# A change to a kernel

A Trainium2 kernel in raw Bass. Each change is traced through the code before it is run; then its result is given, and at the end why.

## The inputs

From the reference program:

~~~python
D_MODEL = 1024
BATCH = 1
SEQ = 256
DEPTH = 1
CHUNK = 64
Q_BLOCK = 128
SB_HEADS = 8
SB_HEAD_DIM = 64
SB_WIDTH = SB_HEADS * SB_HEAD_DIM
RW_HEADS = 8
RW_HEAD_DIM = 64
RW_WIDTH = RW_HEADS * RW_HEAD_DIM
W_LORA = 64
A_LORA = 64
G_LORA = 128
GN_EPS = RW_HEAD_DIM * 1e-5
N_BRANCH = 2
SB_COLS = 3 * SB_WIDTH
RW_COLS = 3 * RW_WIDTH + W_LORA + A_LORA + G_LORA
GATE_COLS = N_BRANCH * D_MODEL
IN_COLS = SB_COLS + RW_COLS + GATE_COLS
D_FF = ((8 * D_MODEL + 3 * 256 - 1) // (3 * 256)) * 256
RMS_EPS = 1e-6
D_MIX = D_MODEL
POOL_WIDTH = D_MIX // 4
POOL_WINDOWS = (2, 4, 8, 16)
N_POOL_GROUPS = len(POOL_WINDOWS)
POOL_GROUP_DIM = POOL_WIDTH // N_POOL_GROUPS
SSD_WIDTH = D_MIX - POOL_WIDTH
SSD_HEAD_DIM = 64
SSD_HEADS = SSD_WIDTH // SSD_HEAD_DIM
SSD_GROUPS = 4
SSD_HEADS_PER_GROUP = SSD_HEADS // SSD_GROUPS
SSD_STATE = 128
SSD_CONV = 4
SSD_CHUNK = 128
SSD_CONV_DIM = SSD_WIDTH + 2 * SSD_GROUPS * SSD_STATE
N_EXPERT_GROUPS = 4
EXPERTS_PER_GROUP = 8
TOP_K = 2
def setup_inputs(seed=0):
    out = dict(first_inputs(seed))
    for name, value in second_inputs(seed + 1).items():
        if name != "x":
            out[name + "_2"] = value
    return out
def setup_inputs(seed=0):
    import zlib
    import numpy as np
    out = dict(_drawn_inputs(seed))
    spreads = {}
    factors = {'lnx_b': 3.911, 'conv_b_2': 3.17, 'b_group_2': 8.0, 'b_router_2': 4.998, 'd_skip_2': 3.068}
    for name, (base, spread) in spreads.items():
        noise = np.random.default_rng([zlib.crc32(name.encode()), seed]).standard_normal(out[name].shape)
        drawn = base * np.exp(spread * noise) if base else spread * noise
        out[name] = __import__('jax').numpy.asarray(drawn.astype(out[name].dtype))
    for name, factor in factors.items():
        out[name] = (out[name] * factor).astype(out[name].dtype)
    return out
~~~

## The kernel

This version passes the check below. Parts that the changes do not touch are left out, as marked.

~~~python
import numpy as np
import concourse.bass as bass
from concourse import mybir
from contextlib import ExitStack
F32 = mybir.dt.float32
F32R = mybir.dt.float32r
U8 = mybir.dt.uint8
I32 = mybir.dt.int32
ALU = mybir.AluOpType
ACT = mybir.ActivationFunctionType
AX = mybir.AxisListType
P = 128
SEQ = 256
NT = SEQ // P
D = 1024
KD = D // P
# ... lines 17 to 41 left out
EF = 512
KE = EF // P
BIG = 1e30
SLOT = 4096
CAP = 64
# ... lines 47 to 59 left out
CONST, NCONST = const_layout()
# ... lines 61 to 63 left out
    same = (i // CH) == (j // CH)
# ... lines 65 to 112 left out
PAR = [
# ... lines 114 to 120 left out
    for rows in PAR:
# ... lines 122 to 129 left out
def plan_banks():
    o = [("par", 0)] + [("hT", 0, kk) for kk in range(4)]
    for mm in RW_ORDER:
# ... lines 133 to 139 left out
    for mm in range(2):
# ... lines 141 to 143 left out
    both = [(i, q) for i in range(NT) for q in range(2)]
# ... lines 145 to 182 left out
ADA_LATE = (6, 7, 8, 9)
# ... lines 184 to 186 left out
NORM1, RW, PROJ, PREP, TOKENS, WKV, GATES, MERGE, POST1, FFN, DOWN, PROJ2, CONV, SCAN, MIXED, MOE = range(16)
BUFFERS = [
# ... lines 189 to 211 left out
    ("mgh", KD * SEQ, MERGE, POST1), ("sil", 2 * SEQ, FFN, FFN), ("dno", NT * D, DOWN, DOWN),
    ("xn2", NT * D, DOWN, PROJ2),
    ("u", NT * POOL, PROJ2, SCAN), ("sz", NT * SSD, PROJ2, MIXED), ("xraw", MX * SEQ, PROJ2, CONV),
    ("xs", MX * SEQ, PROJ2, SCAN), ("band", GRP * (SEQ + P), PROJ2, CONV), ("wp", P, PROJ2, SCAN),
    ("dif", 2 * SEQ, CONV, SCAN), ("dt", 32, CONV, SCAN), ("dtmp", 32, CONV, SCAN), ("da", 32, CONV, SCAN),
    ("acs", 48, CONV, SCAN), ("ea", 32, CONV, SCAN),
# ... lines 218 to 228 stand in the diff
PLACED = {
    "xn0": 0, "kr": 0, "hrw2": 0, "hi0": 0, "mixT": 0, "sa": 0, "ac": 1024, "first_junk": 2048, "qk": 2048,
    "gm": 2048, "xde": 2048, "ew13_1": 2048, "dec": 2816, "az": 4096, "hrw1": 4096, "hi1": 4096, "xtok": 5888,
    "psi": 6144, "ew13_0": 6144, "rz": 7168, "yo": 7424, "dd": 7680, "fT": 8192, "hrw0": 8192, "hh3": 8192,
    "mgh": 8192, "xs": 8192, "xx": 8704, "phi": 9728, "v": 10240, "gates1": 10240, "ew2_3": 10240, "up": 10752,
    "npost": 11264, "xraw": 11776, "xc": 11776, "rT": 12288, "ktok": 12288, "gates2": 12288, "ew2_1": 12288,
    "vT": 13312, "ddT": 13312, "mo": 13312, "hl3": 13312, "orwh": 13312, "cbm": 13312, "fh": 13824, "zb": 14336,
    "hl0": 14336, "st": 14336, "ew2_2": 14336, "btk": 15104, "osbh": 15360, "band": 15360, "wua": 16384, "b": 16384,
    "y": 16384, "ys": 16384, "rt": 16384, "lora": 16896, "hh2": 16896, "onew": 16896, "gT": 17408, "posq": 17408,
    "oneT": 17472, "gate": 17728, "lg": 17792, "dif": 17920, "xn3": 17920, "gup": 18432, "kh": 18432,
# ... lines 239 to 246 stand in the diff
def place(limit):
    at = {name: (PLACED[name], PLACED[name] + w) for name, w, _, _ in BUFFERS}
    for a, _, first, last in BUFFERS:
        for b, _, f, l in BUFFERS:
# ... lines 251 to 255 left out
def build(nc, A, out):
    BANK = plan_banks()
    ctx = ExitStack()
    with ctx:
        sems = {}
        def S(name):
            if name not in sems:
                sems[name] = ctx.enter_context(nc.semaphore(name))
            return sems[name]
        start = {}
        def sb(name, shape, dt=F32):
            start[name] = -(-nc.sbuf_base // 32) * 32
            return ctx.enter_context(nc.sbuf_tensor(name, shape, dt))
        def rounded(name, shape, buffer, words=0):
            return nc.alloc_sbuf_tensor_at(name, [P] + shape, F32R, offset=start[buffer] + 4 * words)
        con = sb("con", [P, NCONST])
# ... lines 272 to 277 left out
        ring = sb("ring", [P, RING, SLOT])
        words = nc.sbuf_bytes_remaining // 4 - 16
        arena = sb("arena", [P, words])
        where = place(words)
        bank = [ctx.enter_context(nc.psum_tensor(f"bank{b}", [P, 512], F32)) for b in range(8)]
# ... lines 283 to 302 left out
        def B(name, *dims):
            a, b = where[name]
            ap = arena[:, a:b]
            if len(dims) == 1:
                return ap.rearrange("p (a b) -> p a b", a=dims[0])
            if len(dims) == 2:
                return ap.rearrange("p (a b c) -> p a b c", a=dims[0], b=dims[1])
            if len(dims) == 3:
# ... lines 311 to 317 stand in the diff
            ("rT", 4), ("lora", 2), ("a", 4), ("lw", 4), ("kk", 4), ("cum", 4), ("qk", 8), ("v", NT)))
        nmr = B("nmr")
        kr = B("kr", PAIRS, NT, 2)
        az, rz = B("az", HEADS), B("rz", HEADS)
        vp, zb = B("vp", NT, HEADS), B("zb", NT, HEADS)
        btok, ktok = B("btok", NT), B("ktok", NT)
        modp = {c: (junk[:, 512 * (c % 2):512 * (c % 2) + 512] if c in ADA_LATE else B("modp", 2)[:, c % 2])
                for c in ADA_EARLY + ADA_LATE}
        gm, dd, ddT, xx, up, tk = (B(n, NT, HEADS) for n in ("gm", "dd", "ddT", "xx", "up", "tk"))
# ... lines 327 to 336 left out
        hT_lo, ring_lo = rounded("h_low", [KD, SEQ], "hT"), rounded("ring_low", [RING, SLOT], "ring")
        merged_hi = rounded("merged_high", [KD, SEQ], "arena", where["mgh"][0])
        merged_lo = [rounded(f"merged_low{n}", [4, SEQ], "arena", where[f"gates{n}"][0]) for n in range(2)]
        u, sz, xraw, xs, band = B("u", NT), B("sz", NT), B("xraw", MX), B("xs", MX), B("band", GRP)
        wp, dif = B("wp", 2), B("dif", 2)
        dtr, dtmp, da = (B(n, NT)[:, :, 0:SH] for n in ("dt", "dtmp", "da"))
# ... lines 343 to 351 stand in the diff
        one, oneT = rounded("one_r", [NT, 2 * P], "arena", where["one"][0]), rounded("one_turned", [SEQ], "arena", where["oneT"][0])
        x_hi, x_lo = (rounded(n, [NT, D], "arena", where[b][0]) for n, b in (("x_high", "xh"), ("x_low", "xn3")))
        y_hi = [rounded(f"y_high{n}", [512], "arena", where[b][0] + EF)[:, :] for n, b in enumerate(("sa", "ac"))]
        a = CONST["gram_mask"][0]
        y_out = con[:, a:a + D].rearrange("p (n c) -> p n c", n=2)
        y_lo = rounded("y_low", [2, 512], "con", a)
# ... lines 358 to 383 left out
        for c, last in enumerate((("qk", 1), ("qk", 3), ("v", 1))):
# ... lines 385 to 395 left out
        stream("sb_out", [(0, cols(A["w_sb_out"][0], 0, D))], ("sem", "sb_used", 1))
# ... lines 397 to 425 left out
        for n, (key, parts, last) in enumerate(W):
# ... lines 427 to 458 left out
            else:
                filled(eng, last)
        WHOLE_NORM = {0: 1, 1: 2, 2: 3, 6: 4}
# ... lines 462 to 467 stand in the diff
                for two in ([base[:, n * SLOT:(n + 1) * SLOT] for n in range(2)], [B(f"ew13_{n}") for n in range(2)])]
# ... lines 469 to 474 stand in the diff
        out_tok = out[0].rearrange("(i p) d -> p i d", p=P)
        block = ctx.enter_context(nc.Block())
        @block.sync
        def _(sp):
            sp.dma_start(xres[:, :, :], x_tok).then_inc(S("x_in"), 16)
            def parameters(t):
                a = 0
                for name, r in PAR[t]:
                    src = A[name].rearrange("x y z -> (x y z)") if len(A[name].shape) == 3 else \
                        A[name].rearrange("x y -> (x y)")
                    sp.dma_start(parrow[a:a + r, t, :], src.rearrange("(r c) -> r c", c=P)).then_inc(S(f"par_in{t}"), 16)
                    a += r
            parameters(0)
            sp.dma_start(con[:, 0:P], A["consts"][:, 0:P]).then_inc(S("ident_in"), 16)
            freed_by = {}
            def bcast(dst, src, n):
                return sp.dma_start(dst, src.partition_broadcast(P)).then_inc(S(n), 16)
            for n, (key, parts, last) in enumerate(W):
                r = n % RING
                if n == 2:
                    sp.dma_start(con[:, P:NCONST], A["consts"][:, P:NCONST]).then_inc(S("con_in"), 16)
                    for t in range(1, NPAR):
                        parameters(t)
                if n == 3:
                    sp.dma_start(wua[0:64, :], A["w_up"][0]).then_inc(S("small_in"), 16)
                    sp.dma_start(wua[64:128, :], A["a_up"][0]).then_inc(S("small_in"), 16)
                    sp.dma_start(gup[:, :], A["g_up"][0]).then_inc(S("small_in"), 16)
                    sp.dma_start(B("lvlf"), A["levels"]).then_inc(S("lvl_in"), 16)
                if key == ("ada", 3):
                    bcast(dtb, A["dt_bias_2"][0], "router_in")
                    sp.dma_start(wgr[:, :, 0:EG], A["w_group_2"][0].rearrange("(p k) c -> p k c", p=P)).then_inc(S("router_in"), 16)
                    sp.dma_start(wgr[:, :, EG:36], A["w_router_2"][0].rearrange("(p k) c -> p k c", p=P)).then_inc(S("router_in"), 16)
# ... lines 507 to 512 left out
                for c0, src in parts:
                    k, w = src.shape[1], src.shape[2]
                    dst = ring[:, r, c0:c0 + k * w].rearrange("p (k c) -> p k c", k=k)
                    if key in PACED:
                        for q in range(4):
                            if q:
                                filled(sp, PACED[key][q - 1])
                            sp.dma_start(dst[:, 2 * q:2 * q + 2, :], src[:, 2 * q:2 * q + 2, :]).then_inc(slot_full[r], 16)
                    else:
                        sp.dma_start(dst, src).then_inc(slot_full[r], 16)
                if key == ("ada", 0):
                    sp.wait_ge(S("bk_bar"), 1)
                    bcast(g1, A["b_ada_2"][0, 2 * D:3 * D], "gate_in")
                    bcast(g2, A["b_ada_2"][0, 5 * D:6 * D], "gate_in")
# ... lines 527 to 537 stand in the diff
                             w2_d[:, bass.ds(e, 1), 2 * c:2 * c + 2, :].rearrange("p e k c -> p (e k) c")
                             ).then_inc(w2_full[q][c], 16)
            sp.wait_ge(S("gms"), NT)
            drained(sp, ("pm",))
            for x in (1, 0):
                if x == 0:
                    for c in range(KE // 2):
                        for y in range(2):
                            load_w2(1, 1, c, y)
# ... lines 547 to 574 stand in the diff
                        sp.wait_ge(S("y_out"), 2 * i + n + 1)
                        sp.dma_start(out_tok[:, i, n * 512:(n + 1) * 512], xres[:, i, n * 512:(n + 1) * 512]).then_inc(S("stored"), 16)
            sp.wait_ge(S("stored"), 16 * 2 * NT)
        @block.tensor
        def _(pe):
# ... lines 580 to 646 left out
            def to_columns(t):
                rows = sum(r for _, r in PAR[t])
                pe.wait_ge(S(f"par_in{t}"), 16 * len(PAR[t]))
                ps = write(pe, ("par", t))
                nc.tensor.transpose(ps[:, 0:rows], parrow[0:rows, t, :], ident[0:rows, 0:rows]).then_inc(*full(("par", t)))
            def lora_out():
# ... lines 653 to 655 left out
                for j in range(2):
                    two = [write(pe, (key, j)) for key in ("lw", "la")]
                    for h in range(2):
                        for n in range(2):
# ... lines 660 to 662 left out
                            if h:
                                last.then_inc(*full((("lw", "la")[n], j)))
                pe.wait_ge(S("lora"), 2)
                for j in range(2):
# ... lines 667 to 670 left out
                    last.then_inc(*full(("lg", j)))
# ... lines 672 to 794 left out
            for j in range(2):
                gate_ps = write(pe, ("ga", j))
                for h in range(4 * j, 4 * j + 4, 2):
# ... lines 798 to 805 left out
                    two = [write(pe, ("l", h + e)) for e in range(2)]
# ... lines 807 to 829 left out
            both = [(i, q) for i in range(NT) for q in range(2)]
# ... lines 831 to 1168 left out
            for i in range(NT):
                pe.wait_ge(S("ys"), i + 1)
# ... lines 1171 to 1206 left out
            last.then_inc(*full(("rt",)))
# ... lines 1208 to 1218 left out
            keep_busy(bank[spare_bank], 2)
            for b in range(8):
                uses = max(t for bb, t in BANK.values() if bb == b) + 1
                pe.wait_ge(bank_free[b], uses)
# ... lines 1223 to 1229 stand in the diff
                for i in range(NT):
                    for n in range(2):
                        mm(bank[2 * i + n][:, 0:512], ident, xres[:, i, n * 512:(n + 1) * 512], start=True, stop=False,
                           skip_group_check=True)
            def gather(half, b0):
                for k in range(4 * half, 4 * half + 4):
# ... lines 1236 to 1240 left out
                    if k % 2:
                        last.then_inc(S("gathered"), 1)
            def both(b, x):
                return bank[b][x * CAP:(x + 1) * CAP, 0:512]
            def hidden(p, q, quads):
                pe.wait_ge(S("hg"), quads * 4)
                if not isinstance(p, int) or p > 0:
# ... lines 1248 to 1259 stand in the diff
                for f in range(KE):
                    last = nc.tensor.transpose(bank[6][:, f * P:(f + 1) * P], ac[:, 0, f * P:(f + 1) * P], ident)
                last.then_inc(S("turns"), 1)
            def turn_weights(q, quads):
                pe.wait_ge(S("onew"), quads)
                for i in range(NT):
                    last = nc.tensor.transpose(bank[7][:, i * P:(i + 1) * P], onew[:, i, q, :], ident)
                last.then_inc(S("w_turns"), 1)
            def expert_out(p, q, turn):
                pe.wait_ge(S("ac_turned"), p + 1)
                for c in range(KE // 2):
                    pe.wait_ge(w2_full[q][c], turn * 32 + 32)
# ... lines 1272 to 1278 stand in the diff
                    last.then_inc(S("w2_used"), 1)
            def combine(p):
                pe.wait_ge(S("y_low"), p * 2 + 2)
# ... lines 1282 to 1290 left out
            pe.wait_ge(S("one"), 1)
# ... lines 1292 to 1295 left out
            with pe.If(many < 1):
# ... lines 1297 to 1301 left out
                with pe.Fori(0, EP // 2 - 1) as it:
                    p = it * 2 + 1
                    hidden(p, 1, it + 1)
                    pe.wait_ge(S("one"), it + 2)
# ... lines 1306 to 1325 left out
                keep_busy(bank[6], 3)
                combine(EP - 1)
            with pe.Else():
                clear_sums()
                with pe.Fori(0, EP // 2) as two:
# ... lines 1331 to 1343 stand in the diff
                                for f in range(KE):
                                    last = nc.tensor.transpose(bank[4 + 2 * i][:, f * P:(f + 1) * P],
                                                               ac[:, i, f * P:(f + 1) * P], ident)
                                last.then_inc(S("turns"), 1)
                            for c in range(KE // 2):
                                pe.wait_ge(w2_full[q][c], two * 32 + 32)
                            for i in range(NT):
# ... lines 1351 to 1357 stand in the diff
                                    last.then_inc(*((S("w13_used"), 4) if i == 0 else (S("w2_used"), 2)))
        @block.scalar
        def _(act):
            A_ = nc.scalar.activation
            def bcast(dst, src, n):
                return act.dma_start(dst, src.partition_broadcast(P)).then_inc(S(n), 16)
# ... lines 1364 to 1395 left out
            def high_half(n, a):
# ... lines 1397 to 1402 left out
                A_(high_of(n)[:, f], ring[:, r, f], ACT.Copy).then_inc(S("high"), 1)
# ... lines 1404 to 1420 left out
            A_(hT_hi[0][:, :, :], hT[:, :, :], ACT.Copy).then_inc(S("h0_high"), 1)
# ... lines 1422 to 1429 left out
            for j in RW_ORDER:
# ... lines 1431 to 1441 left out
                elif j == 3:
# ... lines 1443 to 1449 left out
                    for jj in range(2):
                        ps = filled(act, ("lg", jj))
                        A_(gT[:, 2 * jj:2 * jj + 2, :].rearrange("p a b -> p (a b)"), ps[:, :], ACT.Copy).then_inc(*free(("lg", jj)))
# ... lines 1453 to 1464 left out
            A_(lw, lw, ACT.Exp, scale=DECAY).then_inc(S("e_exc"), 1)
# ... lines 1466 to 1485 left out
            def to_tokens(i):
                ps = filled(act, ("tok", i, 0))
                A_(zb[:, i, :, DH:P], ps[:, :].rearrange("p (h d) -> p h d", h=HEADS), ACT.Copy).then_inc(*free(("tok", i, 0)))
                ps = filled(act, ("tok", i, 1))
                A_(btok[:, i, :], ps[:, :], ACT.Copy).then_inc(*free(("tok", i, 1)))
# ... lines 1491 to 1500 left out
            def ada_rows(c):
                ps = filled(act, ("ad", c))
                dst, src = modp[c], ps[:, :]
                if c in SPREAD_CHUNKS:
                    dst, src = dst.rearrange("p (k q) -> p q k", k=KD), src.rearrange("p (q k) -> p q k", k=KD)
                A_(dst, src, ACT.Copy).then_inc(*free(("ad", c)))
            for p in range(PAIRS):
# ... lines 1508 to 1510 left out
                A_(osb[:, p, :], ps[:, 0:SEQ], ACT.Copy).then_inc(*free(("o", p)))
            both = [(i, q) for i in range(NT) for q in range(2)]
# ... lines 1513 to 1515 left out
            for lv in range(1, LEVELS):
                for i, q in both:
                    ps = filled(act, ("x", i, lv, q))
                    A_(xx[:, i, 4 * q:4 * q + 4, :], four(ps, CH), ACT.Copy).then_inc(*free(("x", i, lv, q)))
                ada_rows(ADA_EARLY[lv + 1])
            for i, q in both:
                ps = filled(act, ("w1", i, q))
                A_(zb[:, i, 4 * q:4 * q + 4, 0:DH], four(ps, CH), ACT.Copy).then_inc(*free(("w1", i, q)))
# ... lines 1524 to 1542 left out
            A_(osb_hi[:, :, :], osb, ACT.Copy).then_inc(S("osb_high"), 1)
# ... lines 1544 to 1553 left out
            A_(orw_hi[:, :, :], orw, ACT.Copy).then_inc(S("orw_high"), 1)
# ... lines 1555 to 1557 left out
            for dm in range(KD):
                act.wait_ge(S("merged"), dm + 1)
                A_(merged_hi[:, dm, :], gates[dm], ACT.Copy).then_inc(S("merged_high"), 1)
# ... lines 1561 to 1564 left out
            pre_norm(2, lambda i: act.wait_ge(S("x_new"), i + 1), junk)
# ... lines 1566 to 1570 left out
            for f in range(KF):
# ... lines 1572 to 1575 left out
                if f % 2:
                    drained(act, ("ff", f - 1))
                    drained(act, ("ff", f))
                    A_(fh[:, f - 1:f + 1, :], fT[:, f - 1:f + 1, :], ACT.Copy).then_inc(S("f_high"), 1)
# ... lines 1580 to 1583 left out
            def bank_square(i, half):
                ps = filled(act, ("dn", i, half))
                next_square()
                A_(junk[:, 0:512], ps[:, :], ACT.Square, accum_out=ss[3][:, 2 * i + half:2 * i + half + 1]).then_inc(S("sq"), 1)
            def tile_square(i):
                act.wait_ge(S("x_new"), 2 + i + 1)
                next_square()
                A_(junk, xres[:, i, :], ACT.Square, accum_out=ss[4][:, i:i + 1]).then_inc(S("sq"), 1)
            def tile_root(n, i):
                act.wait_ge(S("tile_ms"), 2 * i + (n - 3) + 1)
                A_(sd[n][:, i:i + 1], ms[n][:, i:i + 1], ACT.Sqrt).then_inc(S("tile_sd"), 1)
# ... lines 1595 to 1620 left out
            act.dma_start(band, A["bands"].rearrange("p (g t) -> p g t", g=GRP)).then_inc(S("pool_in"), 16)
            for g in range(GRP):
                act.dma_start(wp[64 * (g % 2):64 * (g % 2) + 64, g // 2, :], A["w_pool_2"][0, g]).then_inc(S("pool_in"), 16)
# ... lines 1624 to 1665 left out
            for i in range(NT):
                for a in range(2):
                    ps = filled(act, ("xt", i, a))
                    w = 512 if a == 0 else 256
                    A_(xtok[:, i, 512 * a:512 * a + w], ps[:, 0:w], ACT.Copy).then_inc(*free(("xt", i, a)))
            ps = filled(act, ("bt",))
            A_(btk, ps[:, :], ACT.Copy).then_inc(*free(("bt",)))
            ada_rows(7)
            for a in range(2):
                ps = filled(act, ("cst", a))
                A_(st[:, 384 * a:384 * a + 384], ps[:, 0:384], ACT.Copy).then_inc(*free(("cst", a)))
# ... lines 1677 to 1689 left out
            def last_root(i):
# ... lines 1691 to 1694 left out
                A_(sd[5][:, i:i + 1], ms[5][:, i:i + 1], ACT.Sqrt).then_inc(S("tile_sd"), 1)
# ... lines 1696 to 1703 left out
            def x_high(i):
                act.wait_ge(S("xn"), 6 + i + 1)
                A_(x_hi[:, i, :], xn[3][:, i, :], ACT.Copy).then_inc(S("x_high"), 1)
            last_root(0)
            x_high(0)
            act.wait_ge(S("mod_last"), 1)
            last_columns(0)
# ... lines 1711 to 1717 stand in the diff
            A_(rtb[1][:, 0:NT], rtb[1][:, 0:NT], ACT.Exp).then_inc(S("v_exp"), 1)
            act.wait_ge(S("crowded"), 1)
            many = act.value_load(crowded[0:1, 0:1])
            with act.If(many < 1):
                def gathered(t, half, b):
                    act.wait_ge(S("gathered"), t * 4 + (2 * half + 1))
                    for k2 in range(2):
                        k = 4 * half + k2
                        ins = A_(hg[:, k, :], bank[b][:, k2 * SEQ:(k2 + 1) * SEQ], ACT.Identity, bias=modc[:, 24 + k:25 + k],
                                 scale=modc[:, 32 + k:33 + k])
                    ins.then_inc(S("hg"), 1)
                def silu(p):
                    act.wait_ge(S("w13_used"), p * 4 + 4)
# ... lines 1731 to 1737 stand in the diff
                        A_(y_hi[n], y_out[:, n, :], ACT.Copy).then_inc(S("y_high"), 1)
                def pair(p):
                    silu(p)
                    turned(p)
# ... lines 1742 to 1745 left out
                with act.Fori(0, EP // 2 - 1) as it:
                    p = it * 2 + 1
                    silu(p)
                    gathered(it + 1, 0, 4)
                    turned(p)
# ... lines 1751 to 1758 stand in the diff
                            act.wait_ge(S("hidden"), it * 8 + (4 * x + 2 * i + 2))
# ... lines 1760 to 1766 stand in the diff
                act.wait_ge(S("summed"), i + 1)
                for n in range(2):
                    next_square()
                    A_(square_out[:, 0:512], bank[2 * i + n][:, :], ACT.Square, accum_out=ss[6][:, 2 * i + n:2 * i + n + 1]
# ... lines 1771 to 1774 left out
            act.dma_start(out_tok[:, 1, 512:D], xres[:, 1, 512:D]).then_inc(S("stored"), 16)
        @block.gpsimd
        def _(pool):
            pool.wait_ge(S("csil"), 1)
            nc.gpsimd.tensor_copy(cb, csil.unsqueeze(2).to_broadcast([P, KD, 32])).then_inc(S("cb"), 1)
# ... lines 1780 to 1805 left out
        def _(dve):
# ... lines 1807 to 1815 left out
            def inverse_root(n, halves):
# ... lines 1817 to 1823 left out
                V.tensor_scalar(ms[n][:, 0:NT], src, 1.0 / D, EPS, ALU.mult, ALU.add).then_inc(S("ms"), 1)
                dve.wait_ge(S("sd"), WHOLE_NORM[n])
                link(V.reciprocal(rstd[n][:, 0:NT], sd[n][:, 0:NT]))
            def pre_norm(n, s, spread=False):
                inverse_root(n, 1)
                for i in range(NT):
                    dst, src = xn[s][:, i, :], xres[:, i, :]
                    if spread:
                        dst, src = dst.rearrange("t (k p) -> t k p", k=KD), src.rearrange("t (p k) -> t k p", k=KD)
                    V.tensor_scalar(dst, src, rstd[n][:, i:i + 1], None, ALU.mult).then_inc(S("xn"), 1)
# ... lines 1834 to 1842 left out
            def transposed_low(s, scale, bias):
                for kk in range(4):
# ... lines 1845 to 1847 left out
                    two = slice(2 * kk, 2 * kk + 2)
# ... lines 1849 to 1896 left out
            for n, j in enumerate(RW_ORDER):
                ps = filled(dve, ("rw", j))
                dve.wait_ge(S("rw_own"), n + 1)
                for h in range(2):
                    m = 2 * j + h
                    dst = shifted(m)[:, 1:SEQ]
# ... lines 1903 to 1910 left out
                if j == 3:
# ... lines 1912 to 1918 left out
                    link(V.tensor_copy(lvl[:, :], B("lvlf")))
                    dve.wait_ge(S("con_in"), 16)
                    for jj in range(2):
                        drained(dve, ("lw", jj))
# ... lines 1923 to 1997 left out
            def ada_sum(c):
                ps = filled(dve, ("as", c))
                if c in SPREAD_CHUNKS:
                    o, k0 = 64 * (c % 2), 8 * (c // 2)
# ... lines 2002 to 2010 left out
            both = [(i, q) for i in range(NT) for q in range(2)]
# ... lines 2012 to 2154 left out
                dve.wait_ge(S("tile_sd"), 2 * i + 1)
# ... lines 2156 to 2160 left out
            def normed(i):
                dve.wait_ge(S("sq"), squares + 3 * i + 3)
                V.tensor_scalar(ms[4][:, i:i + 1], ss[4][:, i:i + 1], 1.0 / D, EPS, ALU.mult, ALU.add).then_inc(S("tile_ms"), 1)
                dve.wait_ge(S("tile_sd"), 2 * i + 2)
# ... lines 2165 to 2167 left out
            def tile_low(i, half):
                t = slice(i * P, (i + 1) * P)
                for c in (2 * half, 2 * half + 1):
# ... lines 2171 to 2178 left out
                    two = slice(2 * c, 2 * c + 2)
# ... lines 2180 to 2253 left out
            def skip_and_diagonal(i):
                link(V.tensor_tensor(by_head(ys[:, i]), by_head(xtok[:, i]), cast(dsk.unsqueeze(2), P, SH, DH), ALU.mult))
                for a in range(2):
# ... lines 2257 to 2259 left out
                    V.tensor_tensor(ys[:, i, f], ys[:, i, f], ps[:, 0:w], ALU.add).then_inc(*free(("yd", i, a)))
                for a in range(2):
                    drained(dve, ("yd", i, a))
            def gated_norm(i):
# ... lines 2264 to 2271 left out
                V.tensor_tensor(yg, yg, cast(gss[:, g].unsqueeze(2), P, GRP, GW), ALU.mult).then_inc(S("ys"), 1)
# ... lines 2273 to 2301 left out
            for i in range(NT):
                for n in range(2):
                    f = slice(512 * n, 512 * n + 512)
                    ps = filled(dve, ("mx", i, n))
                    V.tensor_tensor(gated, ps[:, :], g1[:, f], ALU.mult).then_inc(*free(("mx", i, n)))
# ... lines 2307 to 2323 left out
                V.tensor_scalar(ms[5][:, i:i + 1], ss[5][:, i:i + 1], 1.0 / D, EPS, ALU.mult, ALU.add).then_inc(S("tile_ms"), 1)
                dve.wait_ge(S("tile_sd"), 2 * NT + i + 1)
                link(V.reciprocal(rstd[5][:, i:i + 1], sd[5][:, i:i + 1]))
                V.tensor_scalar(xn[3][:, i, :].rearrange("t (k p) -> t k p", k=KD), xres[:, i, :].rearrange("t (p k) -> t k p", k=KD),
# ... lines 2328 to 2334 stand in the diff
                            ALU.add).then_inc(*free(("rt",)))
            drained(dve, ("rt",))
            def first_max(hot, vals, best, rev, n, keep):
# ... lines 2338 to 2350 left out
            V.tensor_tensor(ex_g, lg[:, :, 0:EG], cast(best_g.unsqueeze(2), P, NT, EG), ALU.subtract).then_inc(S("g_shift"), 1)
# ... lines 2352 to 2383 left out
            V.tensor_tensor(one_flat, slot, of_quad(posq, 0), ALU.is_equal).then_inc(S("one"), 1)
            drained(dve, ("rk",))
            V.tensor_scalar(crowded[:, :], most, CAP + 0.5, None, ALU.is_gt).then_inc(S("crowded"), 1)
# ... lines 2387 to 2393 left out
            V.tensor_tensor(gate, hot1, cast(top.unsqueeze(2), P, NT, EXPERTS), ALU.mult).then_inc(S("gate"), 1)
            dve.wait_ge(S("gate"), 1)
# ... lines 2396 to 2403 left out
            with dve.If(many < 1):
                def choose(t):
                    dve.wait_ge(S("gathered"), t * 4)
                    dve.wait_ge(S("onew"), t)
                    V.tensor_tensor(one_flat, slot, of_quad(posq, t), ALU.is_equal).then_inc(S("one"), 1)
                def weigh(t):
                    dve.wait_ge(S("one"), t + 1)
                    if not isinstance(t, int) or t > 0:
                        dve.wait_ge(S("w_turns"), t * 2)
                    V.tensor_tensor(onew_flat, one_flat.bitcast(F32), of_quad(gateq, t), ALU.mult).then_inc(S("onew"), 1)
                def gathered(t, half, b):
                    dve.wait_ge(S("gathered"), t * 4 + (2 * half + 2))
# ... lines 2416 to 2420 left out
                def activate(p):
                    dve.wait_ge(S("sa"), p + 1)
                    V.tensor_tensor(by_row(ac[:, 0, :]), in_rows(sa[:, 0, :]), in_rows(bank[7][:, :]), ALU.mult).then_inc(S("ac"), 1)
                def weights_turned(p):
                    dve.wait_ge(S("w_turns"), p + 1)
                    V.tensor_reduce(slot_gate, bank[7][:, 0:SEQ], AX.X, ALU.add)
                    V.tensor_scalar(oneT[:, :], bank[7][:, 0:SEQ], 0.0, None, ALU.is_gt).then_inc(S("w_turned"), 1)
# ... lines 2428 to 2465 left out
            with dve.Else():
                with dve.Fori(0, EP) as it:
                    for x in range(2):
                        for i in range(NT):
                            dve.wait_ge(S("sa"), it * 4 + (2 * x + i + 1))
                            V.scalar_tensor_tensor(by_row(ac[:, i, :]), in_rows(sa[:, i, :]), gate[:, i, bass.ds(it * 2 + x, 1)],
                                                   in_rows(bank[5 + 2 * i][:, :]), ALU.mult, ALU.mult).then_inc(S("act_out"), 1)
                dve.wait_ge(S("w2_used"), 2 * EP)
                for i in range(NT):
                    for n in range(2):
                        f = slice(512 * n, 512 * n + 512)
                        V.tensor_tensor(gtmp, bank[2 * i + n][:, :], g2[:, f], ALU.mult).then_inc(S("scaled"), 1)
                        dve.wait_ge(S("scaled"), 4 * i + 2 * n + 1)
                        V.tensor_tensor(bank[2 * i + n][:, :], xres[:, i, f], gtmp, ALU.add).then_inc(S("scaled"), 1)
                        dve.wait_ge(S("scaled"), 4 * i + 2 * n + 2)
                V.memset(rs[0:1, 0:1], 0.0).then_inc(S("summed"), NT)
            dve.wait_ge(S("fin_in"), 16)
            for i in range(NT):
# ... lines 2484 to 2486 left out
                V.tensor_scalar(ms[6][:, i:i + 1], ms[6][:, i:i + 1], 1.0 / D, EPS, ALU.mult, ALU.add).then_inc(S("ms"), 1)
# ... lines 2488 to 2517 left out
~~~

## The check

Each version is built for the chip and then run in the instruction-level simulator with its race detector on. The run must end, and the outputs must be finite and agree with the reference within bounds. A version can fail by a data race, a semaphore race, a deadlock, NaN or inf, wrong values, a read of memory that it has not written, or a refusal by the build. The simulator fills memory that was never written with NaN and refuses most reads of bytes that still belong to an earlier tile.

## Change 1, to the kernel above

~~~diff
--- before.py
+++ after.py
@@ -218,11 +218,11 @@
     ("dec", NT * SH * P, SCAN, SCAN), ("cbm", NT * GRP * P, SCAN, SCAN), ("xtok", NT * SSD, SCAN, SCAN),
     ("btk", GRP * P, SCAN, SCAN), ("xc", NT * SSD, SCAN, SCAN), ("xde", SSD, SCAN, SCAN), ("st", SSD, SCAN, SCAN),
     ("yo", SSD, SCAN, SCAN), ("ys", NT * SSD, SCAN, MIXED), ("ysq", NT * SSD, SCAN, MIXED),
-    ("mixT", KD * SEQ, CONV, MIXED), ("gtmp", 512, MOE, MOE),
+    ("mixT", KD * SEQ, CONV, MIXED), ("ew13_2", SLOT // 2, MOE, MOE),
     ("xn3", NT * D, MIXED, MOE), *[(f"ew13_{n}", SLOT, MIXED, MOE) for n in range(2)],
     *[(f"ew2_{n}", SLOT // 2, MIXED, MOE) for n in range(4, 6)], ("sa", 2 * EF, MOE, MOE), ("ac", 2 * EF, MOE, MOE),
-    ("acT", 2 * EF, MOE, MOE), ("lg", NT * 36, MOE, MOE), ("rt", 8 * 64, MOE, MOE), ("gate", 64, MOE, MOE),
-    ("rs", 64, MOE, MOE), ("fin", D, MOE, MOE), ("posq", 64, MOE, MOE), ("gateq", 64, MOE, MOE),
+    ("acT", EF, MOE, MOE), ("lg", NT * 36, MOE, MOE), ("rt", 8 * 64, MOE, MOE), ("gate", 64, MOE, MOE),
+    ("rs", 64, MOE, MOE), ("posq", 64, MOE, MOE), ("gateq", 64, MOE, MOE),
     ("xh", NT * D, MOE, MOE), ("one", 4 * P, MOE, MOE), ("onew", 4 * P, MOE, MOE), ("oneT", SEQ, MOE, MOE),
     *[(f"ew2_{n}", SLOT // 2, MIXED, MOE) for n in range(4)],
 ]
@@ -239,8 +239,8 @@
     "gates3": 18432, "acs": 18432, "ea": 18480, "da": 18512, "dtmp": 18544, "dt": 18576, "parrow": 18944, "u": 18944,
     "vp": 19456, "hh0": 19456, "hi2": 19456, "ew2_5": 19968, "a": 21504, "btok": 21504, "ew2_0": 22016, "bh": 22528,
     "cum": 23552, "gates0": 23552, "hh1": 23552, "dno": 23552, "wp": 23552, "sz": 24064, "xh": 24064, "tmp": 24576,
-    "g1": 25600, "lw": 25600, "gtmp": 26112, "g2": 26624, "lvlf": 26624, "junk": 27648, "bon": 27648, "fin": 27648,
-    "osb": 28672, "kk": 28672, "fpost": 28672, "ysq": 28672, "one": 28672, "acT": 29184, "modp": 29696, "xn1": 29696,
+    "g1": 25600, "lw": 25600, "one": 26112, "g2": 26624, "lvlf": 26624, "junk": 27648, "bon": 27648, "ew13_2": 27648,
+    "osb": 28672, "kk": 28672, "fpost": 28672, "ysq": 28672, "acT": 29696, "modp": 29696, "xn1": 29696,
     "xn2": 29696, "ew2_4": 30208, "kT": 30720, "tk": 20480, "orw": 30720, "ry": 31232, "sil": 31744, "cb": 32256,
     "gateq": 32256, "rs": 32320, "nmr": 32512,
 }
@@ -311,7 +311,8 @@
                 return ap.rearrange("p (a b c d) -> p a b c d", a=dims[0], b=dims[1], c=dims[2])
             return ap
         junk, first_junk, parrow, cb = B("junk"), B("first_junk"), B("parrow", NPAR), B("cb", KD)
-        g1, g2, wua, gup, npost, fpost, fin = (B(n) for n in ("g1", "g2", "wua", "gup", "npost", "fpost", "fin"))
+        g1, g2, wua, gup, npost, fpost = (B(n) for n in ("g1", "g2", "wua", "gup", "npost", "fpost"))
+        fin = B("xh")[:, D:2 * D]
         xn = [B(f"xn{n}", NT) for n in range(4)]
         osb, gT, bon, tmp, bh, kh, kT, vT, bT = (B(n, 4) for n in ("osb", "gT", "bon", "tmp", "bh", "kh", "kT", "vT", "b"))
         rT, lora, aT, lw, kkT, cum, qk, vtok = (B(n, d) for n, d in (
@@ -343,9 +344,10 @@
         acs, ea = B("acs", 3), B("ea", 2)
         dec, cbm = B("dec", NT, SH), B("cbm", NT, GRP)
         xtok, btk, xc, xde, st, yo = B("xtok", NT), B("btk"), B("xc", NT), B("xde"), B("st"), B("yo")
-        ys, ysq, mixT, gtmp = B("ys", NT), B("ysq", NT), B("mixT", KD), B("gtmp")
+        ys, ysq, mixT, gtmp = B("ys", NT), B("ysq", NT), B("mixT", KD), B("xn3")[:, 2 * EF:3 * EF]
         gated, mixed_junk = B("ysq")[:, 0:512], B("ysq")[:, 512:512 + D]
-        sa, ac, acT = B("sa", NT), B("ac", NT), B("acT", NT, KE)
+        sa, ac = B("sa", NT), B("ac", NT)
+        acT = [B("acT", KE), B("xn3")[:, 0:EF].rearrange("p (f t) -> p f t", f=KE)]
         lg, gate, rs = B("lg", NT), B("gate", NT), B("rs")
         posq, gateq, onew, square_out = B("posq"), B("gateq"), B("onew", NT, 2), B("xh")[:, 0:D]
         hg = hT
@@ -462,6 +464,7 @@
         EP = EXPERTS // 2
         LEADING = 4
         w13_full = [S(f"w13_full{c}") for c in range(KD // 2)]
+        w13_head = [S(f"w13_head{q}") for q in range(2)]
         w2_full = [[S(f"w2_full{q}{c}") for c in range(KE // 2)] for q in range(2)]
         base = ring[:, :, :].rearrange("p r w -> p (r w)")
         w13s = [[x.rearrange("p (k c) -> p k c", k=4) for x in two]
@@ -469,6 +472,11 @@
         w2s = [[[base[:, 2 * SLOT + c * SLOT // 2:2 * SLOT + (c + 1) * SLOT // 2] for c in range(2)], [B(f"ew2_{4 + c}") for c in range(2)]],
                [[B(f"ew2_{2 * x + c}") for c in range(2)] for x in range(2)]]
         w2s = [[[c.rearrange("p (k c) -> p k c", k=2) for c in x] for x in q] for q in w2s]
+        head_odd = B("ew13_2", 2)
+        def w13_rows(odd, x, k0, k1):
+            if odd and x == 0 and k1 <= 2:
+                return head_odd[:, k0:k1, :]
+            return w13s[x][k0 // 4][:, k0 % 4:k0 % 4 + k1 - k0, :]
         w13_d = A["w13_2"][0].rearrange("e (p k) c -> p e k c", p=P)
         w2_d = A["w2_2"][0].rearrange("e (p k) c -> p e k c", p=P)
         x_tok = A["x"][0].rearrange("(i p) d -> p i d", p=P)
@@ -527,11 +535,13 @@
                     sp.dma_start(b_perm, A["b_ada_2"][0, 3 * D:5 * D].rearrange("(s p k) -> p s k", s=2, k=KD)
                                  ).then_inc(S("gate_in"), 16)
                 freed_by[r] = last
-            def load_w13(p, c, x):
-                e = p * 2 + x
-                sp.dma_start(w13s[x][c // 2][:, 2 * (c % 2):2 * (c % 2) + 2, :],
-                             w13_d[:, bass.ds(e, 1), 2 * c:2 * c + 2, :].rearrange("p e k c -> p (e k) c")
-                             ).then_inc(w13_full[c], 16)
+            def load_w13(p, c, x, odd, rows=(0, 2), landed=None):
+                e, (r0, r1) = p * 2 + x, rows
+                dst = w13_rows(odd, x, 2 * c + r0, 2 * c + r1)
+                if landed is None:
+                    landed = w13_head[odd] if (c, x) == (0, 0) else w13_full[c]
+                sp.dma_start(dst, w13_d[:, bass.ds(e, 1), 2 * c + r0:2 * c + r1, :].rearrange("p e k c -> p (e k) c")
+                             ).then_inc(landed, 16)
             def load_w2(p, q, c, x):
                 e = p * 2 + x
                 sp.dma_start(w2s[q][x][c],
@@ -547,28 +557,35 @@
                     for r in range(RING):
                         filled(sp, freed_by[r])
                 for c in range(KD // 2):
-                    load_w13(0, c, x)
+                    load_w13(0, c, x, 0)
                 for c in range(KE // 2):
                     load_w2(0, 0, c, x)
-            def next_w13(p):
+            sp.wait_ge(S("tile_sd"), 3 * NT)
+            load_w13(1, 0, 0, 1)
+            def next_w13(p, odd, prev, last=False):
                 for c in range(KD // 2):
+                    rows, both_x = (0, 2), ((1,) if c == 0 else (0, 1))
+                    if c == 0 and prev is not None:
+                        sp.wait_ge(S("w13_used"), prev * 4 + 1)
+                        load_w13(p + 1, 0, 0, odd)
                     sp.wait_ge(S("w13_used"), p * 4 + (c + 1))
-                    for x in range(2):
-                        load_w13(p + 1, c, x)
+                    for x in both_x:
+                        load_w13(p + 1, c, x, odd, rows)
             def next_w2(p, q, used):
                 for c in range(KE // 2):
                     sp.wait_ge(S("w2_used"), used + (c + 1))
                     for x in range(2):
                         load_w2(p + 2, q, c, x)
-            with sp.Fori(0, LEADING // 2) as it:
+            for p in range(LEADING):
+                next_w13(p, (p + 1) % 2, p - 1 if p else None)
+                next_w2(p, p % 2, 2 * p)
+            next_w13(LEADING, 1, LEADING - 1)
+            def next_two(it, last=False):
                 for q in range(2):
-                    next_w13(it * 2 + q)
-                    next_w2(it * 2 + q, q, it * 4 + 2 * q)
-            next_w13(LEADING)
+                    next_w13(it * 2 + (LEADING + 1 + q), q, it * 2 + (LEADING + q), last and q == 1)
+                    next_w2(it * 2 + (LEADING + q), q, it * 4 + 2 * (LEADING + q))
             with sp.Fori(0, EP // 2 - 1 - LEADING // 2) as it:
-                for q in range(2):
-                    next_w13(it * 2 + (LEADING + 1 + q))
-                    next_w2(it * 2 + (LEADING + q), q, it * 4 + 2 * (LEADING + q))
+                next_two(it)
             for i in range(NT):
                 for n in range(2):
                     if (i, n) != (1, 1):
@@ -1223,7 +1240,7 @@
             def clear_sums():
                 pe.wait_ge(S("zero"), 1)
                 for b in range(4):
-                    mm(bank[b][:, 0:512], rs[0:1, 0:1].to_broadcast([1, P]), gtmp[0:1, 0:512], start=True, stop=False,
+                    mm(bank[b][:, 0:512], rs[0:1, 0:1].to_broadcast([1, P]), con[0:1, 0:512], start=True, stop=False,
                        skip_group_check=True)
             def residual_sums():
                 pe.wait_ge(S("x_new"), 6)
@@ -1248,12 +1265,15 @@
                     pe.wait_ge(S("ac_turned"), p)
                     pe.wait_ge(S("w_turned"), p)
                 for c in range(KD // 2):
-                    pe.wait_ge(w13_full[c], p * 32 + 32)
+                    if c == 0:
+                        pe.wait_ge(w13_head[q], quads * 16)
+                    per = 16 if c == 0 else 32
+                    pe.wait_ge(w13_full[c], p * per + per)
                     for k in (2 * c, 2 * c + 1):
                         for half in range(2):
                             for x in range(2):
                                 last = mm(both(6 + half, x), hg[:, k, (2 * q + x) * CAP:(2 * q + x + 1) * CAP],
-                                          w13s[x][k // 4][:, k % 4, half * EF:(half + 1) * EF], start=(k == 0), stop=(k == KD - 1))
+                                          w13_rows(q, x, k, k + 1)[:, 0, half * EF:(half + 1) * EF], start=(k == 0), stop=(k == KD - 1))
                     last.then_inc(S("w13_used"), 1)
             def turn_ac(p):
                 pe.wait_ge(S("ac"), p + 1)
@@ -1272,7 +1292,7 @@
                     for n in range(2):
                         for f in (2 * c, 2 * c + 1):
                             for x in range(2):
-                                last = mm(both(4 + n, x), acT[:, 0, f, x * CAP:(x + 1) * CAP],
+                                last = mm(both(4 + n, x), acT[0][:, f, x * CAP:(x + 1) * CAP],
                                           w2s[q][x][f // 2][:, f % 2, n * 512:(n + 1) * 512], start=(f == 0), stop=(f == KE - 1))
                         if c == KE // 2 - 1 and n == 0:
                             last.then_inc(S("y_first"), 1)
@@ -1331,13 +1351,15 @@
                     for q in range(2):
                         it = two * 2 + q
                         for c in range(KD // 2):
-                            pe.wait_ge(w13_full[c], it * 32 + 32)
+                            per = 16 if c == 0 else 32
+                            pe.wait_ge(w13_full[c], it * per + per)
+                        pe.wait_ge(w13_head[q], two * 16 + 16)
                         for x in range(2):
                             for i in range(NT):
                                 for half in range(2):
                                     for k in range(KD):
                                         last = mm(bank[4 + 2 * i + half][:, 0:512], hT[:, k, i * P:(i + 1) * P],
-                                                  w13s[x][k // 4][:, k % 4, half * EF:(half + 1) * EF], start=(k == 0), stop=(k == KD - 1))
+                                                  w13_rows(q, x, k, k + 1)[:, 0, half * EF:(half + 1) * EF], start=(k == 0), stop=(k == KD - 1))
                                     last.then_inc(S("hidden"), 1)
                             for i in range(NT):
                                 pe.wait_ge(S("act_out"), it * 4 + (2 * x + i + 1))
@@ -1351,7 +1373,7 @@
                                 pe.wait_ge(S("turned"), it * 4 + (2 * x + i + 1))
                                 for n in range(2):
                                     for f in range(KE):
-                                        last = mm(bank[2 * i + n][:, 0:512], acT[:, i, f, :],
+                                        last = mm(bank[2 * i + n][:, 0:512], acT[i][:, f, :],
                                                   w2s[q][x][f // 2][:, f % 2, n * 512:(n + 1) * 512],
                                                   start=False, stop=False, skip_group_check=True)
                                 if x == 1:
@@ -1711,7 +1733,6 @@
             last_root(1)
             last_columns(1)
             x_high(1)
-            bcast(fin, A["final_norm_w"], "fin_in")
             act.wait_ge(S("g_shift"), 1)
             A_(rtb[0][:, 0:NT * EG], rtb[0][:, 0:NT * EG], ACT.Exp).then_inc(S("g_exp"), 1)
             act.wait_ge(S("v_gap"), 1)
@@ -1731,7 +1752,7 @@
                     A_(sa[:, 0, :], bank[6][:, :], ACT.Silu).then_inc(S("sa"), 1)
                 def turned(p):
                     act.wait_ge(S("turns"), p + 1)
-                    A_(acT[:, 0, :, :], bank[6][:, :].rearrange("p (f t) -> p f t", f=KE), ACT.Copy).then_inc(S("ac_turned"), 1)
+                    A_(acT[0][:, :, :], bank[6][:, :].rearrange("p (f t) -> p f t", f=KE), ACT.Copy).then_inc(S("ac_turned"), 1)
                 def slots_out(p):
                     for n in range(2):
                         act.wait_ge(S("y_slots"), p * 2 + (n + 1))
@@ -1751,8 +1772,12 @@
                     gathered(it + 1, 1, 4)
                     slots_out(p)
                     pair(it * 2 + 2)
+                act.wait_ge(S("gathered"), 2 * EP)
+                bcast(fin, A["final_norm_w"], "fin_in")
                 pair(EP - 1)
             with act.Else():
+                act.wait_ge(S("gathered"), 4)
+                bcast(fin, A["final_norm_w"], "fin_in")
                 with act.Fori(0, EP) as it:
                     for x in range(2):
                         for i in range(NT):
@@ -1760,7 +1785,7 @@
                             A_(sa[:, i, :], bank[4 + 2 * i][:, :], ACT.Silu).then_inc(S("sa"), 1)
                         for i in range(NT):
                             act.wait_ge(S("turns"), it * 4 + (2 * x + i + 1))
-                            A_(acT[:, i, :, :], bank[4 + 2 * i][:, :].rearrange("p (f t) -> p f t", f=KE), ACT.Copy
+                            A_(acT[i][:, :, :], bank[4 + 2 * i][:, :].rearrange("p (f t) -> p f t", f=KE), ACT.Copy
                                ).then_inc(S("turned"), 1)
             load_root(2)
             for i in range(NT):
@@ -2328,7 +2353,6 @@
                                 rstd[5][:, i:i + 1], None, ALU.mult).then_inc(S("xn"), 1)
             last_columns(1)
             x_low(0)
-            V.memset(gtmp[0:1, 0:512], 0.0)
             V.memset(rs[0:1, 0:1], 0.0).then_inc(S("zero"), 1)
             ps = filled(dve, ("rt",))
             V.tensor_tensor(lg, ps[:, 0:NT * 64].rearrange("p (i c) -> p i c", i=NT)[:, :, 0:36], cast(rbias.unsqueeze(1), P, NT, 36),
~~~

### Trace

1. Inventory, in diff order.
 - BUFFERS and PLACED: `gtmp` and `fin` go, `ew13_2` (2048 words) arrives at 27648, `acT` halves to 512 words at 29696, `one` moves from 28672 to 26112.
 - Views: `fin` becomes the second half of `xh`, `gtmp` becomes `xn3[1024:1536]`, and `acT` becomes a list whose entry 1 is `xn3[0:512]`.
 - `w13_head[0..1]`, `head_odd` and `w13_rows` are new.
 - SP: `load_w13`, a wait on `tile_sd`, an early load, an unrolled leading part, `next_two`.
 - PE: `clear_sums` reads `con`; `hidden` and the dense branch wait on `w13_head`; `acT` indexing changes.
 - ACT: the `fin` load moves into both branches.
 - DVE: the memset of `gtmp` goes.

2. Space. Do the MOE-phase ranges stay disjoint? From 16384 up: rt to 16896, onew 17408, posq 17472, oneT 17728, gate 17792, lg 17864, xn3 17920-19968, ew2_5 22016, ew2_0 24064, xh 26112, one 26624, g2 27648, ew13_2 29696, acT 30208, ew2_4 32256, gateq 32320, rs. Below that: sa, ac, ew13_1 2048-6144, ew13_0 10240, ew2_3, ew2_1, ew2_2 to 16384. All abut without overlap, and the arena's top does not grow.

3. Shapes. `B("ew13_2", 2)` is [P,2,1024]. `w13s[x][k//4]` has four rows of 1024 words, so a row is 1024 either way. For c=0 the destination is `head_odd[:, 0:2]`; for c=3, k0=6 gives `w13s[x][1][:, 2:4]`. On PE, k=1 with q=1 and x=0 gives `head_odd[:, 1:2]`, and k=2 gives ring row 2. Loader and reader agree.

4. Could the early load `load_w13(1, 0, 0, 1)` land on live bytes? It writes 27648-29696, which held `junk` (late `modp`) and the `ysq` scratch `gated` and `mixed_junk`. SP waits `S("tile_sd"), 3 * NT` = 6.
 - The increments are four `tile_root` calls and two `last_root` calls, all on ACT, so 6 means `last_root(1)` completed.
 - `last_root(1)` waits on `tile_ms`, made from ss[5] after the squares; `gated` is consumed by DVE before those.
 - For late `modp`, ACT passes `act.wait_ge(S("mod_last"), 1)` before `last_columns(0)`, and that stands ahead of `last_root(1)`. The increment of `mod_last` is left out; its name and its use before reading `modc[24..39]` place it after the late chunks are consumed.
 The chain orders the load. SP's wait does not depend on any later SP load, so it cannot block itself.

5. Counts, first trips. Initial loads for p=0: `w13_head[0]`=16, `w13_full[0]`=16 (x=1 only), the other `w13_full[c]`=32. The early load gives `w13_head[1]`=16. `hidden(0)` waits head[0]≥16, full[0]≥16, full[c]≥32. `next_w13(0, 1, None)` waits `w13_used`≥1 and loads only x=1 of c=0, so full[0]=32, then both x for c=1..3. `hidden(1,1,1)` waits head[1]≥16, full[0]≥32, full[1]≥64. Met exactly.

6. Is a slot overwritten too soon? `next_w13(1, 0, 0)` waits `w13_used`≥1 and loads pair 2 into ring rows 0-1 while `hidden(1)` may run. `hidden(1)` reads rows 0-1 of x=0 from `head_odd`, and `hidden(0)` finished those rows at the increment to 1. `next_w13(2, 1, 1)` waits ≥5 and refills `head_odd`, whose reader was c=0 of `hidden(1)`, which makes the 5. The x=1 rows still wait on p*4+1. PE matmuls complete in program order, by the Trainium skill's TensorE page, so the increment covers them.

7. Middle and last. `next_w13(4, 1, 3)` waits 13 and loads pair 5. `next_two(0)`: p=5 loads pair 6 with odd=0 and prev=4, wait 17; p=6 loads pair 7 with odd=1. The loop runs 5 trips, ending with p=14, pair 15, odd=1. Odd heads are 1,3,...,15, eight loads, 128. `hidden` multiplies by `quads`, which also gates `hg` at 4 per quad; the printed call has p=it*2+1 with it+1. The other calls are left out, but the `hg` use requires p//2+1.

8. Could two transfers share a count? The Trainium skill's DMA page warns that only the full 16 means landed, and two DMAs in flight on one semaphore can fool a wait. Pair 3's head is issued after `w13_used`≥5, which PE reaches only after its head[1]≥16. Pair 2's head likewise follows head[0]≥16. Full[0] has one transfer per pair, issued after the previous one was consumed. That is the reason for splitting by parity, and it holds.

9. Dense branch. PE waits full[0]≥it*16+16 and head[q]≥two*16+16; it=1 gives 32 and 16, it=15 gives 256 and 128. `w13_used` grows by 4 per pair, after all hidden matmuls of both x, so every SP wait is later than needed but reachable.

10. `fin` over `x_hi[:, 1]`. In the sparse branch ACT waits `gathered`≥2*EP=32; each quad gives 4 (k odd, eight k) and there are 8 quads, so every gather has finished. PE issues quad 7 inside the loop, before `pair(EP-1)`, so ACT's wait does not hold it up. `square_out` is the other half of `xh`. DVE's `fin_in`≥16 is met once, since only one branch runs.

11. In the dense branch ACT waits `gathered`≥4. Does quad 0 get gathered before the branch? The lines between `pe.wait_ge(S("one"), 1)` and `with pe.If` are left out. The wait for quad 0's choice stands before the `If`, and four hidden lines follow it, which fits two gathers plus the `crowded` wait and load. Nothing printed shows a hang, though this is the least visible spot.

12. `acT[1]` and `gtmp` lie on `x_lo`. `acT[1]` is written by ACT only in the dense branch, after `gathered`≥4, past the gather reads. `gtmp` is written by DVE after `w2_used`≥2*EP and then read with the `scaled` waits. It does not overlap `acT[1]` (0-512 against 1024-1536). Printed sparse code does not use `gtmp`.

13. `clear_sums` now multiplies `rs[0,0]`=0 by `con[0:1, 0:512]`. `zero` is still incremented by the `rs` memset. `con` is filled by DMA for all columns, `con_in` was consumed long before, and `y_out` over it is written only in the sparse branch. The largest constant named is BIG=1e30, finite, so products are 0. `con` is F32 as `gtmp` was, so the operand is legal.

14. `one` now covers the upper half of `g1`. `g1`'s last read is on DVE in the `mx` loop; the `one` write is on DVE much later, after waits on results descended from that loop. Its PE readers wait `one`.

15. Weighing. No fault follows from the printed lines. The riskiest new access is the early load into `ew13_2`, closed by `sp.wait_ge(S("tile_sd"), 3 * NT)` together with `mod_last` ahead of `last_root(1)`. Next is the dense wait on `gathered`, resting on lines left out. The forecast is a pass, with the small remaining weight on a hang or a race.

Verdict before the run: it passes the check (chance of passing: 85 in 100).

### Result

The version passed the check.

## Why change 1 passed

A near version failed with a data race:

~~~text
RaceCondition: Single-core race (core 0)
WRITE(arena) without proper synchronization with prior op WRITE(arena) that updates w13_head1 to 16, but this WRITE only waited on w13_head1 >= 0. Both are SDMA packets (numbered per (queue, engine) ring, over the whole run, in the order their producers registered them): prior is packets on HWDGE queue of SP (qSPDynamicHW) engines 0,1,2,3,4,5,6,7,8,9,10,11,12,13,14,15 (#137 on engine 0); current is packets on HWDGE queue of SP (qSPDynamicHW) engines 0,1,2,3,4,5,6,7,8,9,10,11,12,13,14,15 (#138 on engine 0): same ring (engine 0), but no packet from #137 up to (not including) #138 carries DMB or  [cut]
[cut]
~~~

From that version to this one:

~~~diff
--- before.py
+++ after.py
@@ -565,5 +565,5 @@
             def next_w13(p, odd, prev, last=False):
                 for c in range(KD // 2):
-                    rows, both_x = (0, 2), (0, 1)
+                    rows, both_x = (0, 2), ((1,) if c == 0 else (0, 1))
                     if c == 0 and prev is not None:
                         sp.wait_ge(S("w13_used"), prev * 4 + 1)
~~~

The likeliest place to break is the head load of an odd pair: pair 1's first rows are fetched early by `load_w13(1, 0, 0, 1)` into `head_odd`, counted on `w13_head[1]`, before any consumer has run. `next_w13(0, 1, None)` then handles the same pair. `both_x` there is `(1,)` at `c == 0`, so x=0 is not loaded again.

The near version had `(0, 1)`. After `w13_used` reached 1, raised in either branch by pair 0's matmuls, which do not wait on `w13_head[1]`, SP issued the same load a second time. The message names exactly that: the prior write takes `w13_head1` to 16, and the next packet (#138 after #137, same ring) "only waited on w13_head1 >= 0".

The deciding rule is stated by the message and by the Trainium skill's DMA page: two writes of the same bytes by two DMAs on one queue are not ordered by the queue; a wait on the first one's full completion count orders them.

For later pairs the load is ordered: `sp.wait_ge(S("w13_used"), prev * 4 + 1)` gives 5 for pair 3, and PE raises that count only after passing `pe.wait_ge(w13_head[q], quads * 16)` for pair 1, or `pe.wait_ge(w13_head[q], two * 16 + 16)` in the dense branch.

The doubled load would also have put two increments of 16 per pair on each `w13_head`, from pair 1 on, against one per pair in PE's waits; that consequence was not run.

On a chip. No chip run of this version is shown, and a pass in the simulator leaves that open.

The trace in hindsight. Steps 5 and 8 decided it: step 5 records that `next_w13(0, 1, None)` "loads only x=1 of c=0", and step 8 shows each later head load follows the previous one's landing. Neither quotes the `both_x` line that the near version lacked.

Step 2 is false in "All abut without overlap": `lg` ends at 17792 + 72 = 17864 and `xn3` begins at 17920, a gap of 56 words; there is no overlap.

Left-out lines carried parts of step 4 (`mod_last`, judged by its name), step 10 (PE's quad 7), step 11 (`gathered` in the dense branch) and step 13 (the contents of `con`). The pass settles these for the branch that ran; which branch that was is not shown.

To carry over. When a load is hoisted ahead of a loop that prefetches the same rows, check that the loop skips those rows, and that each reload of the buffer follows a wait reached only after the previous load's full count.
